# A change to a kernel

A Trainium2 kernel in raw Bass for eight cores. Each change is traced through the code before it is run; then its result is given, and at the end why.

## The inputs

From the reference program:

~~~python
D_MODEL = 1024
BATCH = 8
SEQ = 2048
DEPTH = 1
HEAD_DIM = 64
N_HEADS_A = 8
N_KV_A = 2
N_HEADS_B = 8
N_KV_B = 2
WIDTH_A = N_HEADS_A * HEAD_DIM
WIDTH_B = N_HEADS_B * HEAD_DIM
MIX_WIDTH = WIDTH_A + WIDTH_B
KV_A = N_KV_A * HEAD_DIM
KV_B = N_KV_B * HEAD_DIM
SPLIT_SIZES = (WIDTH_A, KV_A, KV_A, WIDTH_A, WIDTH_B, KV_B, KV_B, WIDTH_B)
IN_COLS = sum(SPLIT_SIZES)
Q_BLOCK = 128
WINDOW = 128
GRID_W = 64
ROPE_THETA = 10000.0
N_BUCKETS = 32
MAX_DISTANCE = 128
EPS = 1e-6
MASK_VALUE = -1e30
def setup_inputs(seed: int = 0) -> dict:
    key = jax.random.key(seed)
    ks = jax.random.split(key, 14)
    f32 = jnp.float32
    x = jax.random.normal(ks[0], (BATCH, SEQ, D_MODEL), f32)
    c = jax.random.normal(ks[1], (BATCH, D_MODEL), f32)
    w_ada = jax.random.normal(ks[2], (DEPTH, D_MODEL, 3 * D_MODEL), f32) * (0.3 * D_MODEL ** -0.5)
    b_ada = jax.random.normal(ks[3], (DEPTH, 3 * D_MODEL), f32) * 0.01
    g_pre = 1.0 + 0.05 * jax.random.normal(ks[4], (DEPTH, D_MODEL), f32)
    g_post = 1.0 + 0.05 * jax.random.normal(ks[5], (DEPTH, D_MODEL), f32)
    w_in = jax.random.normal(ks[6], (DEPTH, D_MODEL, IN_COLS), f32) * D_MODEL ** -0.5
    qn_a = 1.0 + 0.05 * jax.random.normal(ks[7], (DEPTH, HEAD_DIM), f32)
    kn_a = 1.0 + 0.05 * jax.random.normal(ks[8], (DEPTH, HEAD_DIM), f32)
    sink_b = jax.random.normal(ks[9], (DEPTH, N_HEADS_B), f32)
    w_out = jax.random.normal(ks[10], (DEPTH, MIX_WIDTH, D_MODEL), f32) * MIX_WIDTH ** -0.5
    rel_table = jax.random.normal(ks[11], (N_BUCKETS, N_HEADS_B), f32) * 0.5
    return {"x": x, "c": c, "w_ada": w_ada, "b_ada": b_ada, "g_pre": g_pre,
            "g_post": g_post, "w_in": w_in, "qn_a": qn_a, "kn_a": kn_a,
            "sink_b": sink_b, "w_out": w_out, "rel_table": rel_table}
~~~

## The kernel

This version passes the check below. Parts that the changes do not touch are left out, as marked.

~~~python
import contextlib
import numpy as np
import concourse.bass as bass
import concourse.mybir as mybir
from concourse.bass_utils import run_bass_kernel_spmd
F32 = mybir.dt.float32
BF16 = mybir.dt.bfloat16
AF = mybir.ActivationFunctionType
ALU = mybir.AluOpType
AX = mybir.AxisListType
S = 2048
D = 1024
NT = 16
KC = 8
EPS = 1e-6
N_CORES = 8
def _t5_bucket(rel):
    nb = 16
    max_exact = 8
    ret = (rel > 0).astype(np.int32) * nb
    n = np.abs(rel)
    nf = np.maximum(n, max_exact).astype(np.float32)
    large = max_exact + (np.log(nf / np.float32(max_exact)) / np.float32(np.log(128 / max_exact)) * np.float32(nb - max_exact)).astype(np.int32)
    large = np.minimum(large, nb - 1)
    return ret + np.where(n < max_exact, n, large)
def _constants():
# ... lines 27 to 34 left out
    rope = np.tile(np.concatenate([cos_a, cos_b, sin_a, sin_b], axis=1), (4, 1)).astype(np.float32)
# ... lines 36 to 46 left out
def build_program():
    nc = bass.Bass("TRN2", target_bir_lowering=False)
    def din(name, shape):
        return nc.dram_tensor(name, list(shape), F32, kind="ExternalInput").ap()
    x_d = din("x", [S, D])
    cT_d = din("cT", [128, 8])
    wada_d = din("w_ada", [D, 3 * D])
    badaT_d = din("b_adaT", [128, 24])
    bgate_d = din("b_gate", [1, D])
    gpreT_d = din("g_preT", [128, 8])
    gpost_d = din("g_post", [1, D])
    win_d = din("w_in", [D, 2560])
    gains_d = din("gains", [128, 4])
    sink_d = din("sink", [1, 8])
    rel_d = din("rel_table", [32, 8])
    wout_d = din("w_out", [D, D])
    rope_d = din("rope", [128, 192])
    onehot_d = din("onehot", [32, 512])
    madd8_d = din("madd8", [8, 512])
    cbf_d = din("cbf", [128, 384])
    out_d = nc.dram_tensor("out", [S, D], F32, kind="ExternalOutput").ap()
    scr_t = nc.dram_tensor("scr", [8, 128, 512], F32, kind="Internal")
    scr_d = scr_t.ap()
    wada_v = wada_d.rearrange("(kc p) n -> p kc n", p=128)
    win_v = win_d.rearrange("(kc p) n -> p kc n", p=128)
    wout_v = wout_d.rearrange("(kc p) n -> p kc n", p=128)
    x_v = x_d.rearrange("(b p) d -> b p d", p=128)
    out_v = out_d.rearrange("(b p) d -> b p d", p=128)
    with contextlib.ExitStack() as stack:
        TOTAL_WORDS = 52880
        big = stack.enter_context(nc.sbuf_tensor("big", [128, TOTAL_WORDS], F32))
        psum = stack.enter_context(nc.psum_tensor("psum", [128, 8, 512], F32))
        def sem(name):
            return stack.enter_context(nc.semaphore(name))
        off = [0]
        def region(words):
            o = off[0]
            off[0] += words
            return o
# ... lines 86 to 98 left out
        assert off[0] <= TOTAL_WORDS
        def f32v(o, n, parts=slice(0, 128)):
            return big[parts, o:o + n]
        def bf16v(o, nwords, parts=slice(0, 128)):
            return big[parts, o:o + nwords].bitcast(BF16)
        hT = bf16v(o_hT, 8192).rearrange("p (k t) -> p k t", k=8)
        GT = bf16v(o_G, 8192).rearrange("p (k t) -> p k t", k=8)
        QKA = bf16v(o_QKA, 5120).rearrange("p (k t) -> p k t", k=5)
        QB = bf16v(o_QB, 4096).rearrange("p (k t) -> p k t", k=4)
        KB = bf16v(o_KB, 1024)
        V = bf16v(o_V, 2048).rearrange("p (b d) -> p b d", b=16)
        BT = f32v(o_BT, 3072).rearrange("p (h j) -> p h j", h=8)
        GG = f32v(o_GG, 1024)
# ... lines 112 to 116 left out
        SLOT_KB, SLOT_QB, SLOT_GB = 7, (8, 9, 10, 11), (0, 1, 2, 3)
        SLOT_GA = (4, 5, 6, 4)
        SLOT_WO = (0, 1, 5, 6, 2, 3, 7, 8)
        sm = [o_SM]
        def small(words):
            o = sm[0]
            sm[0] += words
            return o
# ... lines 125 to 131 left out
        modT = f32v(small(16), 16)
        a1 = f32v(small(8), 8)
        ss1 = f32v(small(16), 16)
        rstd1 = f32v(small(16), 16)
# ... lines 136 to 150 left out
        NXT = len(xt)
# ... lines 152 to 162 left out
        oh = big[0:32, o_BT + 8:o_BT + 520]
        frow = big[0:8, o_BT + 520:o_BT + 1032]
        madd = big[0:8, o_BT + 1032:o_BT + 1544]
        PT = [bf16v(o_A + i * 512, 512).rearrange("p (u q) -> p u q", u=2) for i in range(4)]
        Os = f32v(o_A + 2048, 512)
        Rs = f32v(o_A + 2560, 512)
        etmp = [f32v(o_A + 3072 + i * 512, 512) for i in range(2)]
        s4 = [f32v(o_B + i * 1536, 1536).rearrange("p (h j) -> p h j", h=4) for i in range(2)]
        P4 = [bf16v(o_B + 3072 + i * 768, 768).rearrange("p (h j) -> p h j", h=4) for i in range(2)]
        PTB = [bf16v(o_B + 4608 + i * 1536, 1536).rearrange("p (b q) -> p b q", b=24) for i in range(2)]
        ytile = [f32v(o_QKA + i * 1024, 1024) for i in range(3)]
        xr = [f32v(o_QB + i * 1024, 1024) for i in range(3)]
        junk5 = PT[0]
        def bank(b, parts=slice(0, 128)):
            return psum[parts, b, :]
        def bank_bf(b):
            return psum[:, b, :].bitcast(BF16)
        lo, hi = slice(0, 64), slice(64, 128)
        d_c, d_bada, d_gpre, d_gains, d_rope = sem("d_c"), sem("d_bada"), sem("d_gpre"), sem("d_gains"), sem("d_rope")
        d_rel, d_oh, d_madd, d_sink, d_cbf = sem("d_rel"), sem("d_oh"), sem("d_madd"), sem("d_sink"), sem("d_cbf")
        d_scr, d_bt, d_bgate, d_gpost = sem("d_scr"), sem("d_bt"), sem("d_bgate"), sem("d_gpost")
        d_wada = [sem(f"d_wada{i}") for i in range(4)]
        d_wgate = sem("d_wgate")
        d_xt = [sem(f"d_xt{i}") for i in range(NXT)]
        d_wqk, d_wv = sem("d_wqk"), sem("d_wv")
        d_slot = [sem(f"d_slot{i}") for i in range(12)]
        d_wo = [sem(f"d_wo{i}") for i in range(8)]
        d_shuf = [sem(f"d_shuf{i}") for i in range(12)]
        d_ptb = [sem(f"d_ptb{i}") for i in range(2)]
        d_xr = [sem(f"d_xr{i}") for i in range(3)]
        d_out = [sem(f"d_out{i}") for i in range(3)]
        s_init, s_cexp, s_cact, s_mod, s_a1 = sem("s_init"), sem("s_cexp"), sem("s_cact"), sem("s_mod"), sem("s_a1")
        s_sq1, s_ln1, s_rstd, s_xn, s_T, s_hT = sem("s_sq1"), sem("s_ln1"), sem("s_rstd"), sem("s_xn"), sem("s_T"), sem("s_hT")
        s_rtab, s_brow, s_frow, s_nsink = sem("s_rtab"), sem("s_brow"), sem("s_frow"), sem("s_nsink")
        s_rmm, s_rsq, s_rss, s_rln, s_rrq = sem("s_rmm"), sem("s_rsq"), sem("s_rss"), sem("s_rln"), sem("s_rrq")
        s_rt, s_radd, s_rst = sem("s_rt"), sem("s_radd"), sem("s_rst")
        s_v, s_vev, s_pf, s_pfe = sem("s_v"), sem("s_vev"), sem("s_pf"), sem("s_pfe")
        s_qk, s_exp, s_pv, s_apc, s_ap = sem("s_qk"), sem("s_exp"), sem("s_pv"), sem("s_apc"), sem("s_ap")
        s_f, s_kq, s_tanh, s_gt = sem("s_f"), sem("s_kq"), sem("s_tanh"), sem("s_gt")
        s_g1, s_gr, s_g2, s_gg = sem("s_g1"), sem("s_gr"), sem("s_g2"), sem("s_gg")
        s_bqk, s_ttr, s_bts, s_bex, s_bes = sem("s_bqk"), sem("s_ttr"), sem("s_bts"), sem("s_bex"), sem("s_bes")
        s_bden, s_br, s_bn, s_bpv, s_bo = sem("s_bden"), sem("s_br"), sem("s_bn"), sem("s_bpv"), sem("s_bo")
        s_bp0 = sem("s_bp0")
        s_y, s_ysq, s_yln, s_yrstd, s_yt, s_yadd = sem("s_y"), sem("s_ysq"), sem("s_yln"), sem("s_yrstd"), sem("s_yt"), sem("s_yadd")
        def rope_banks(r):
            return (2, 3) if r % 2 == 0 else (4, 5)
        def n_rt(r):
            return 11 * (r // 3) + (0, 3, 7)[r % 3]
        pre_jobs = [("kb", 0, 0), ("qb", 0, 0), ("qb", 1, 0), ("qb", 2, 0), ("qb", 3, 0), ("kb", 0, 1)]
        itersA = [(hp, qc, kb) for hp in range(4) for qc in range(4) for kb in range(NT)]
        nA = len(itersA)
        def a_banks(i):
            return (0, 1) if i % 2 == 0 else (2, 3)
# ... lines 216 to 226 left out
        for nt in range(1, 4):
# ... lines 228 to 237 left out
        before = {}
# ... lines 239 to 241 left out
        for i, k, a, b in jobs:
            kind = "kq" if k in ("kb", "qb") else "g" if k in ("ga", "gb") else k
            number[(k, a, b)] = count.get(kind, 0)
            count[kind] = count.get(kind, 0) + 1
            if k not in ("bqk", "bpv", "g1", "g2"):
                number[("f", k, a, b)] = count.get("f", 0)
                count["f"] = count.get("f", 0) + 1
            if k == "bqk":
                before[(k, a, b)] = (last_in[6], last_in[7])
                last_in[6] = last_in[7] = (k, a, b)
            else:
                bank_of[(k, a, b)] = 6 + turn
                before[(k, a, b)] = last_in[6 + turn]
                last_in[6 + turn] = (k, a, b)
                turn = 1 - turn
        def keys(n):
            return (1 if n == 0 else 0), (2 if n == NT - 1 else 3)
        def sp_program(e):
            e.dma_start(out=c_sb, in_=cT_d).then_inc(d_c, 16)
            e.dma_start(out=badaT, in_=badaT_d).then_inc(d_bada, 16)
            e.dma_start(out=gpreT, in_=gpreT_d).then_inc(d_gpre, 16)
            for tb in range(4):
                e.dma_start(out=xt[tb], in_=x_v[tb]).then_inc(d_xt[tb], 16)
            e.dma_start(out=ropec, in_=rope_d).then_inc(d_rope, 16)
            e.dma_start(out=gains, in_=gains_d).then_inc(d_gains, 16)
            e.dma_start(out=rel33, in_=rel_d).then_inc(d_rel, 16)
            e.dma_start(out=oh, in_=onehot_d).then_inc(d_oh, 16)
            e.dma_start(out=madd, in_=madd8_d).then_inc(d_madd, 16)
            e.dma_start(out=sinkb, in_=bass.AP(sink_d.tensor, 0, [[0, 128], [1, 8]])).then_inc(d_sink, 16)
            e.wait_ge(d_wada[2], 16)
            for tb in range(4, NXT):
                e.dma_start(out=xt[tb], in_=x_v[tb]).then_inc(d_xt[tb], 16)
            for nt in range(4):
                for tb in range(NXT + 4 * nt, min(NXT + 4 * nt + 4, NT)):
                    e.wait_ge(s_xn, tb - NXT + 1)
                    e.dma_start(out=xt[tb % NXT], in_=x_v[tb]).then_inc(d_xt[tb % NXT], 16)
                for r in range(3 * nt, 3 * nt + 3):
                    sp_shuffle(e, r, nt)
                if nt == 1:
                    e.wait_ge(s_frow, 1)
                    e.dma_start(out=scr_d, in_=frow.unsqueeze(1).broadcast_to([8, 128, 512])).then_inc(d_scr, 16)
                if nt == 2:
                    e.wait_ge(d_scr, 16)
                    e.dma_start(out=BT, in_=bass.AP(scr_t, 127, [[511, 128], [65536, 8], [1, 384]])).then_inc(d_bt, 16)
            e.dma_start(out=GG[0:1, :], in_=gpost_d).then_inc(d_gpost, 16)
            for n in range(NT):
                for hb in range(2):
                    e.wait_ge(s_bn, 2 * n + hb + 1)
                    if n == 0:
                        e.wait_ge(s_bp0, hb + 1)
                    if n >= 2:
                        e.wait_ge(s_bpv, n - 1)
                    e.dma_start_transpose(out=PTB[n % 2][:, 12 * hb:12 * hb + 12, :], in_=P4[hb].rearrange("p h j -> p (h j)")).then_inc(d_ptb[hb], 16)
                if n == 11:
                    e.wait_ge(s_gt, number[("gb", 3, 3)] + 1)
                    e.dma_start(out=grow, in_=bgate_d).then_inc(d_bgate, 16)
            for tb in range(3):
                e.dma_start(out=xr[tb], in_=x_v[tb]).then_inc(d_xr[tb], 16)
            for tb in range(NT):
                e.wait_ge(s_yadd, tb + 1)
                e.dma_start(out=out_v[tb], in_=ytile[tb % 3]).then_inc(d_out[tb % 3], 16)
                if tb + 3 < NT:
                    e.dma_start(out=xr[tb % 3], in_=x_v[tb + 3]).then_inc(d_xr[tb % 3], 16)
            for i in range(3):
                e.wait_ge(d_out[i], 16 * len(range(i, NT, 3)))
        def sp_shuffle(e, r, nt):
            tsl = slice(nt * 512, (nt + 1) * 512)
            st = stage[r % 2]
            e.wait_ge(s_rst, r + 1)
            for q in range(4):
                if r % 3 == 0:
                    d0 = 64 * (q % 2) + 32 * (q // 2)
                    e.dma_start(out=QKA[d0:d0 + 32, 4, tsl], in_=st[32 * q:32 * q + 32, 0, :]).then_inc(d_shuf[r], 16)
                else:
                    for s in range(2):
                        d0 = 64 * (q // 2) + 32 * s
                        e.dma_start(out=QKA[d0:d0 + 32, 2 * (r % 3 - 1) + q % 2, tsl], in_=st[32 * q:32 * q + 32, s, :]).then_inc(d_shuf[r], 16)
        def pool_program(e):
            e.dma_start(out=cbf, in_=cbf_d).then_inc(d_cbf, 16)
            for cb in range(4):
                e.dma_start(out=wab[cb], in_=wada_v[:, :, cb * 512:(cb + 1) * 512]).then_inc(d_wada[cb], 16)
            e.dma_start(out=Wqkv[:, :, 0:640], in_=win_v[:, :, 0:640]).then_inc(d_wqk, 16)
            e.dma_start(out=Wqkv[:, :, 640:896], in_=win_v[:, :, 640:896]).then_inc(d_wv, 16)
# ... lines 325 to 327 left out
            for tab, a0 in ((cosT, 0), (sinT, 96)):
                e.tensor_tensor(out=tab.rearrange("p (r c) -> p r c", r=32), in0=ropec[:, a0:a0 + 32].unsqueeze(2).broadcast_to([128, 32, 64]),
                                in1=ropec[:, a0 + 32:a0 + 96].unsqueeze(1).broadcast_to([128, 32, 64]), op=ALU.mult).then_inc(s_rtab, 1)
            for r in range(12):
                pool_rope(e, r)
# ... lines 333 to 356 left out
        def pool_rope(e, r):
            a, b = t1[r % 2], t2[r % 2]
            e.wait_ge(s_rt, n_rt(r + 1))
            if r >= 1 and r % 3 < 2:
                e.wait_ge(s_radd, 2 * r)
            if r % 3 == 0:
                e.tensor_tensor(out=a[lo, 0, :], in0=a[lo, 0, :], in1=b[lo, 0, :], op=ALU.subtract).then_inc(s_radd, 1)
                e.wait_ge(s_radd, 2 * r + 1)
                e.tensor_tensor(out=a[hi, 0, :], in0=a[hi, 0, :], in1=b[hi, 0, :], op=ALU.add).then_inc(s_radd, 1)
            else:
                e.tensor_tensor(out=a[:, 0, :], in0=a[:, 0, :], in1=b[:, 0, :], op=ALU.subtract).then_inc(s_radd, 1)
                e.tensor_tensor(out=a[:, 1, :], in0=a[:, 1, :], in1=b[:, 1, :], op=ALU.add).then_inc(s_radd, 1)
        def pool_b_norm(e, n, hb):
            c0, c1 = keys(n)
            jsl = slice(128 * c0, 128 * c1)
            i0 = 8 * n + 4 * hb
            e.wait_ge(s_br, 2 * n + hb + 1)
            if n == 0:
                e.memset(P4[hb][:, :, 0:128], 0.0).then_inc(s_bp0, 1)
            if n >= 1:
                e.wait_ge(d_ptb[hb], 16 * n)
            e.tensor_tensor(out=P4[hb][:, :, jsl], in0=s4[hb][:, :, jsl], in1=den[:, i0:i0 + 4].unsqueeze(2).broadcast_to([128, 4, 128 * (c1 - c0)]),
                            op=ALU.mult).then_inc(s_bn, 1)
        def pe_program(e):
            e.wait_ge(d_rel, 16)
            e.wait_ge(d_oh, 16)
            e.matmul(bank(6, slice(0, 8)), rel33, oh, start=True, stop=True).then_inc(s_brow, 1)
            e.wait_ge(d_cbf, 16)
            pe_transpose(e, 0, (0, 1))
            e.wait_ge(s_cact, 4)
            for cb in range(4):
                e.wait_ge(d_wada[cb], 16)
                for j in range(4):
                    fc = cb * 4 + j
                    for kc in range(KC):
                        mm = e.matmul(bank(7)[:, fc:fc + 1], wab[cb][:, kc, j * 128:(j + 1) * 128], cact_bf[:, kc:kc + 1],
                                      start=(kc == 0), stop=(kc == KC - 1))
                mm.then_inc(s_mod, 1)
            pe_transpose(e, 0, (2, 3))
            e.wait_ge(s_frow, 1)
            for nt in range(4):
                r = 3 * nt
                pe_rope_proj(e, r, nt)
                pe_rope_proj(e, r + 1, nt)
                pe_rope_sum(e, r)
                pe_v(e, 2 * nt)
                pe_rope_proj(e, r + 2, nt)
                pe_rope_sum(e, r + 1)
                pe_v(e, 2 * nt + 1)
                if nt < 3:
                    pe_transpose(e, nt + 1, (0, 1))
                    pe_rope_sum(e, r + 2)
                    pe_transpose(e, nt + 1, (2, 3))
                else:
                    pe_pre(e, 0)
                    pe_rope_sum(e, r + 2)
                    for i in range(1, len(pre_jobs)):
                        pe_pre(e, i)
            pe_a_qk(e, 0)
            pe_a_qk(e, 1)
            for i in range(nA):
                if i + 2 < nA:
                    pe_a_qk(e, i + 2)
                pe_a_pv(e, i)
                for k, a, b in aux[i]:
                    if k == "bqk":
                        pe_b_qk(e, a, b)
                    elif k == "bpv":
                        pe_b_pv(e, a)
                    elif k == "g1":
                        pe_gate(e, a)
                    elif k == "g2":
                        pe_gate_bcast(e, a)
                    else:
                        pe_feat(e, k, a, b)
            for ch in range(8):
                e.wait_ge(d_wo[ch], 16)
            for tb in range(NT):
                pe_out(e, tb)
        def pe_transpose(e, nt, fills):
            for f in fills:
                tps = bank_bf(f % 2).rearrange("p (k t) -> p k t", k=2)
                if 4 * nt + f >= 2:
                    e.wait_ge(s_hT, 2 * (4 * nt + f - 1))
                for i in range(4):
                    e.wait_ge(s_xn, 4 * nt + i + 1)
                    for k in range(2):
                        kc = 2 * f + k
                        mm = e.transpose(tps[:, k, i * 128:(i + 1) * 128], xn[i][:, kc * 128:(kc + 1) * 128], ident_bf)
                mm.then_inc(s_T, 1)
        def pe_rope_proj(e, r, nt):
            ba, bb = rope_banks(r)
            tsl = slice(nt * 512, (nt + 1) * 512)
            if r == 0:
                e.wait_ge(d_wqk, 16)
            if r % 3 == 0:
                e.wait_ge(s_hT, 8 * (nt + 1))
            if r >= 2:
                e.wait_ge(s_rt, n_rt(r - 1))
                e.wait_ge(s_rsq, r - 1)
            if r % 3 == 0:
                cols = ((ba, 0),)
            else:
                c0 = 128 + 256 * (r % 3 - 1)
                cols = ((ba, c0), (bb, c0 + 128))
            for b, c0 in cols:
                for kc in range(KC):
                    mm = e.matmul(bank(b), Wqkv[:, kc, c0:c0 + 128], hT[:, kc, tsl], start=(kc == 0), stop=(kc == KC - 1))
            mm.then_inc(s_rmm, 1)
        def pe_rope_sum(e, r):
            e.wait_ge(s_rsq, r + 1)
            if r >= 1:
                e.wait_ge(s_rln, r)
            if r % 3 == 0:
                e.matmul(bank(6), sel_k, sq[r % 2][:, 0, :], start=True, stop=True).then_inc(s_rss, 1)
            else:
                e.matmul(bank(6), sel_q, sq[r % 2][:, 0, :], start=True, stop=False)
                e.matmul(bank(6), sel_q, sq[r % 2][:, 1, :], start=False, stop=True).then_inc(s_rss, 1)
        def pe_v(e, i):
            if i == 0:
                e.wait_ge(d_wv, 16)
                e.wait_ge(s_a1, 1)
            if i >= 1:
                e.wait_ge(s_vev, i)
            for half in range(2):
                tb = 2 * i + half
                for kc in range(KC):
                    mm = e.matmul(bank(7)[:, half * 256:(half + 1) * 256], hT[:, kc, tb * 128:(tb + 1) * 128], Wqkv[:, kc, 640:896],
                                  start=(kc == 0), stop=(kc == KC - 1))
            mm.then_inc(s_v, 1)
        def pe_pre(e, i):
            k, j, nt = pre_jobs[i]
            slot = SLOT_KB if k == "kb" else SLOT_QB[j]
            if nt == 0:
                e.wait_ge(d_slot[slot], 16)
            if i < 2:
                e.wait_ge(s_hT, 32)
            if i >= 2:
                e.wait_ge(s_pfe, i - 1)
            for kc in range(KC):
                mm = e.matmul(bank(i % 2), wslot[slot][:, kc, :], hT[:, kc, nt * 512:(nt + 1) * 512], start=(kc == 0), stop=(kc == KC - 1))
            mm.then_inc(s_pf, 1)
        def pe_a_qk(e, i):
            hp, qc, kb = itersA[i]
            sL, sU = a_banks(i)
            if hp == 0 and qc == 0 and kb % 4 == 0:
                e.wait_ge(d_shuf[3 * (kb // 4)], 64)
            if hp % 2 == 0 and kb == 0:
                e.wait_ge(d_shuf[3 * qc + 1 + hp // 2], 128)
            if i == 0:
                e.wait_ge(s_pfe, 6)
            if i == 1:
                e.wait_ge(s_rt, n_rt(11))
                e.wait_ge(s_rsq, 11)
            if i >= 2:
                e.wait_ge(s_exp, i - 1)
            qsl, ksl = slice(qc * 512, (qc + 1) * 512), slice(kb * 128, (kb + 1) * 128)
            e.matmul(bank(sL), QKA[lo, 4, ksl], QKA[lo, hp, qsl], start=True, stop=True)
            e.matmul(bank(sU), QKA[hi, 4, ksl], QKA[hi, hp, qsl], start=True, stop=True).then_inc(s_qk, 1)
# ... lines 516 to 549 left out
        def pe_feat(e, k, j, nt):
# ... lines 551 to 559 left out
            else:
                slot = SLOT_GA[j]
                if nt == 0:
                    e.wait_ge(d_slot[slot], 32 if j == 3 else 16)
            pe_wait_aux_bank(e, (k, j, nt), b)
            for kc in range(KC):
                mm = e.matmul(bank(b), wslot[slot][:, kc, :], hT[:, kc, nt * 512:(nt + 1) * 512], start=(kc == 0), stop=(kc == KC - 1))
            mm.then_inc(s_f, 1)
        def pe_gate(e, n):
            b = bank_of[("g1", n, 0)]
            e.wait_ge(d_wgate, 16 * (n + 1))
            pe_wait_aux_bank(e, ("g1", n, 0), b)
            for kc in range(KC):
                mm = e.matmul(bank(b, slice(0, 1)), cact_bf[:, kc:kc + 1], wgate[:, kc, :], start=(kc == 0), stop=(kc == KC - 1))
            mm.then_inc(s_g1, 1)
        def pe_gate_bcast(e, n):
            b = bank_of[("g2", n, 0)]
            pe_wait_aux_bank(e, ("g2", n, 0), b)
            e.wait_ge(s_gr, 2 * n + 2)
            e.matmul(bank(b), ones_f[0:1, :], grow[:, n * 512:(n + 1) * 512], start=True, stop=True).then_inc(s_g2, 1)
# ... lines 580 to 595 left out
        def pe_b_pv(e, n):
            b = bank_of[("bpv", n, 0)]
            c0, c1 = keys(n)
            pt = PTB[n % 2].rearrange("p (g u j c) q -> p g u j c q", g=2, u=2, j=2)
            pe_wait_aux_bank(e, ("bpv", n, 0), b)
            for hb in range(2):
                e.wait_ge(d_ptb[hb], 16 * (n + 1))
            for c in range(c0, c1):
                for u, parts in ((0, lo), (1, hi)):
                    mm = e.matmul(bank(b, parts), V[:, n - 1 + c, 128 + 64 * u:192 + 64 * u], pt[:, :, u, :, c, :], start=(c == c0), stop=(c == c1 - 1))
            mm.then_inc(s_bpv, 1)
        def pe_out(e, tb):
            b0 = 0 if tb % 2 == 0 else 2
            if tb % 4 == 0:
                e.wait_ge(s_ap, 6 * (13 + tb // 4))
                e.wait_ge(s_bo, min(tb + 4, NT))
            if tb < 2:
                e.wait_ge(s_exp, nA - 1 + tb)
            if tb >= 2:
                e.wait_ge(s_yt, tb - 1)
            for n in range(2):
                for ch in range(8):
                    mm = e.matmul(bank(b0 + n), GT[:, ch, tb * 128:(tb + 1) * 128], woslot[SLOT_WO[ch]][:, n * 512:(n + 1) * 512],
                                  start=(ch == 0), stop=(ch == 7))
            mm.then_inc(s_y, 1)
        def act_program(e):
            e.wait_ge(d_c, 16)
            e.activation(out=e_sb, in_=c_sb, func=AF.Exp, scale=-1.0).then_inc(s_cexp, 1)
            e.wait_ge(s_init, 6)
            act_x(e, 0)
            for nt in range(4):
                r = 3 * nt
                act_rope_sq(e, r)
                act_rope_sq(e, r + 1)
                act_rope_rq(e, r)
                if nt < 3:
                    act_x(e, nt + 1)
                act_v(e, 2 * nt)
                act_rope_sq(e, r + 2)
                act_rope_rq(e, r + 1)
                act_v(e, 2 * nt + 1)
                act_rope_rq(e, r + 2)
            for i in range(len(pre_jobs)):
                act_pre(e, i)
            for i in range(nA + 4):
                if i < nA:
                    act_a_exp(e, i)
                if 2 <= i < nA + 2:
                    for k, a, b in aux[i - 2]:
                        if k in ("ga", "gb"):
                            act_tanh(e, k, a, b)
                if 3 <= i < nA + 3:
                    for k, a, b in aux[i - 3]:
                        if k == "bqk":
                            act_b_exp(e, a, b)
            for tb in range(NT):
                b0 = 0 if tb % 2 == 0 else 2
                yps = psum[:, b0:b0 + 2, :]
                e.wait_ge(s_y, tb + 1)
                e.activation(out=junk5, in_=yps, func=AF.Square, accum_out=ss5[:, tb:tb + 1]).then_inc(s_ysq, 1)
                e.wait_ge(s_ysq, tb + 1)
                e.activation(out=rstd5[:, tb:tb + 1], in_=ss5[:, tb:tb + 1], func=AF.Ln, scale=1.0 / D, bias=4 * EPS).then_inc(s_yln, 1)
                e.wait_ge(s_yln, tb + 1)
                e.activation(out=rstd5[:, tb:tb + 1], in_=rstd5[:, tb:tb + 1], func=AF.Exp, scale=-0.5).then_inc(s_yrstd, 1)
        def act_x(e, nt):
            for tb in range(4 * nt, 4 * nt + 4):
                e.wait_ge(d_xt[tb % NXT], 16 * (tb // NXT + 1))
                if tb >= 1:
                    e.wait_ge(s_sq1, tb)
                e.activation(out=junk, in_=xt[tb % NXT], func=AF.Square, accum_out=ss1[:, tb:tb + 1]).then_inc(s_sq1, 1)
            bsl = slice(4 * nt, 4 * nt + 4)
            e.wait_ge(s_sq1, 4 * nt + 4)
            e.activation(out=rstd1[:, bsl], in_=ss1[:, bsl], func=AF.Ln, scale=1.0 / D, bias=EPS).then_inc(s_ln1, 1)
            e.wait_ge(s_ln1, nt + 1)
            e.activation(out=rstd1[:, bsl], in_=rstd1[:, bsl], func=AF.Exp, scale=-0.5).then_inc(s_rstd, 1)
        def act_rope_sq(e, r):
            ba, bb = rope_banks(r)
            e.wait_ge(s_rmm, r + 1)
            if r >= 2:
                e.wait_ge(s_rss, r - 1)
            if r % 3 == 0:
                e.activation(out=sq[r % 2][:, 0, :], in_=bank(ba), func=AF.Square).then_inc(s_rsq, 1)
            else:
                e.activation(out=sq[r % 2], in_=psum[:, ba:ba + 2, :], func=AF.Square).then_inc(s_rsq, 1)
        def act_rope_rq(e, r):
            e.wait_ge(s_rss, r + 1)
            if r >= 2:
                e.wait_ge(s_rst, r - 1)
            e.activation(out=rq[r % 2], in_=bank(6), func=AF.Ln, scale=1.0 / 64, bias=EPS).then_inc(s_rln, 1)
            e.wait_ge(s_rln, r + 1)
            e.activation(out=rq[r % 2], in_=rq[r % 2], func=AF.Exp, scale=-0.5).then_inc(s_rrq, 1)
        def act_v(e, i):
            e.wait_ge(s_v, i + 1)
            e.activation(out=V[:, 2 * i:2 * i + 2, :], in_=bank(7).rearrange("p (b d) -> p b d", b=2), func=AF.Copy).then_inc(s_vev, 1)
        def act_pre(e, i):
            k, j, nt = pre_jobs[i]
            tsl = slice(nt * 512, (nt + 1) * 512)
            e.wait_ge(s_pf, i + 1)
            if i == 0:
                e.wait_ge(s_xn, NT)
            e.activation(out=KB[:, tsl] if k == "kb" else QB[:, j, tsl], in_=bank(i % 2), func=AF.Copy).then_inc(s_pfe, 1)
        def act_a_exp(e, i):
            sL, sU = a_banks(i)
            e.wait_ge(s_qk, i + 1)
            if i == 0:
                e.wait_ge(s_rt, n_rt(12))
            if i >= 4:
                e.wait_ge(s_pv, i - 3)
            e.activation(out=PT[i % 4], in_=psum[:, sL:sL + 2, :], func=AF.Exp, scale=0.125).then_inc(s_exp, 1)
        def act_tanh(e, k, j, nt):
            m = number[(k, j, nt)]
            e.wait_ge(s_f, number[("f", k, j, nt)] + 1)
            if m >= 2:
                e.wait_ge(s_gt, m - 1)
            e.activation(out=etmp[m % 2], in_=bank(bank_of[(k, j, nt)]), func=AF.Tanh, scale=0.5).then_inc(s_tanh, 1)
        def act_b_exp(e, n, j):
            hb, jj = j // 2, j % 2
# ... lines 713 to 720 left out
            if jj == 1:
                e.wait_ge(s_bts, 2 * n + hb + 1)
                e.activation(out=es[:, i0:i0 + 4], in_=es[:, i0:i0 + 4], func=AF.Exp).then_inc(s_bes, 1)
        def dve_program(e):
            e.memset(ones_bf, 1.0).then_inc(s_init, 1)
            e.memset(ones_f, 1.0).then_inc(s_init, 1)
            e.memset(ss1, 0.0).then_inc(s_init, 1)
            e.memset(ss5, 0.0).then_inc(s_init, 1)
            e.memset(den, 0.0).then_inc(s_init, 1)
            e.memset(nm, 0.0).then_inc(s_init, 1)
            e.wait_ge(s_cexp, 1)
            e.tensor_scalar(out=e_sb, in0=e_sb, scalar1=1.0, scalar2=1.0, op0=ALU.add, op1=ALU.mult).then_inc(s_cact, 1)
            e.wait_ge(s_cact, 1)
            e.reciprocal(out=e_sb, in_=e_sb).then_inc(s_cact, 1)
            e.wait_ge(s_cact, 2)
            e.tensor_tensor(out=cact_f, in0=c_sb, in1=e_sb, op=ALU.mult).then_inc(s_cact, 1)
            e.wait_ge(s_cact, 3)
            e.tensor_copy(out=cact_bf, in_=cact_f).then_inc(s_cact, 1)
            dve_xn(e, 0)
            e.wait_ge(d_sink, 16)
            e.tensor_scalar(out=nsink, in0=sinkb, scalar1=-1.0, scalar2=1.0, op0=ALU.mult, op1=ALU.mult).then_inc(s_nsink, 1)
            e.wait_ge(s_brow, 1)
            e.wait_ge(d_madd, 16)
            e.scalar_tensor_tensor(out=frow, in0=bank(6, slice(0, 8)), scalar=8.0, in1=madd, op0=ALU.mult, op1=ALU.add).then_inc(s_frow, 1)
            e.wait_ge(s_mod, 4)
            e.wait_ge(d_bada, 16)
            e.wait_ge(d_gpre, 16)
            e.tensor_tensor(out=modT, in0=bank(7)[:, 0:16], in1=badaT[:, 0:16], op=ALU.add).then_inc(s_a1, 1)
            e.wait_ge(s_a1, 1)
            e.scalar_tensor_tensor(out=a1, in0=modT[:, 8:16], scalar=1.0, in1=gpreT, op0=ALU.add, op1=ALU.mult).then_inc(s_a1, 1)
            e.wait_ge(s_a1, 2)
            e.wait_ge(d_gains, 16)
            dve_hT(e, 0)
            for nt in range(4):
                r = 3 * nt
                dve_rope_t(e, r, nt)
                dve_rope_t(e, r + 1, nt)
                dve_rope_out(e, r)
                if nt < 3:
                    dve_xn(e, nt + 1)
                dve_rope_t(e, r + 2, nt)
                dve_rope_out(e, r + 1)
                if nt < 3:
                    dve_hT(e, nt + 1)
                dve_rope_out(e, r + 2)
            e.wait_ge(s_rst, 12)
            e.wait_ge(d_shuf[10], 128)
            e.wait_ge(d_shuf[11], 128)
            e.wait_ge(d_bt, 16)
            e.wait_ge(s_nsink, 1)
            for i in range(nA + 6):
                g, kb = i // NT, i % NT
                if i < nA and kb == NT - 1:
                    dve_a_copy(e, g)
                if i < nA:
                    for k, a, b in aux[i]:
                        if k == "bqk":
                            dve_b_scores(e, a, b)
                        elif k == "bpv":
# ... lines 780 to 784 left out
                        elif k in ("kb", "qb"):
                            dve_kq(e, k, a, b)
                        else:
                            dve_gt(e, k, a, b)
                if g >= 1 and kb < 4:
# ... lines 790 to 792 left out
                if 5 <= i < nA + 5:
                    for k, a, b in aux[i - 5]:
                        if k == "bqk" and b % 2 == 1:
                            dve_b_den(e, a, b // 2)
            for tb in range(NT):
                b0 = 0 if tb % 2 == 0 else 2
                yi = tb % 3
                e.wait_ge(s_yrstd, tb + 1)
                if tb >= 3:
                    e.wait_ge(d_out[yi], 16 * (tb // 3))
                e.scalar_tensor_tensor(out=ytile[yi].rearrange("p (u q) -> p u q", u=2), in0=psum[:, b0:b0 + 2, :], scalar=rstd5[:, tb:tb + 1],
                                       in1=GG.rearrange("p (u q) -> p u q", u=2), op0=ALU.mult, op1=ALU.mult).then_inc(s_yt, 1)
                e.wait_ge(s_yt, tb + 1)
                e.wait_ge(d_xr[yi], 16 * (tb // 3 + 1))
                e.tensor_tensor(out=ytile[yi], in0=ytile[yi], in1=xr[yi], op=ALU.add).then_inc(s_yadd, 1)
        def dve_xn(e, nt):
            e.wait_ge(s_rstd, nt + 1)
            if nt >= 1:
                e.wait_ge(s_T, 4 * nt)
            for i in range(4):
                tb = 4 * nt + i
                e.tensor_scalar_mul(out=xn[i], in0=xt[tb % NXT], scalar1=rstd1[:, tb:tb + 1]).then_inc(s_xn, 1)
        def dve_hT(e, nt):
            for kc in range(KC):
                if kc % 2 == 0:
                    e.wait_ge(s_T, 4 * nt + kc // 2 + 1)
                src = bank_bf((kc // 2) % 2).rearrange("p (k t) -> p k t", k=2)
                e.tensor_scalar(out=hT[:, kc, nt * 512:(nt + 1) * 512], in0=src[:, kc % 2, :], scalar1=a1[:, kc:kc + 1], scalar2=modT[:, kc:kc + 1],
                                op0=ALU.mult, op1=ALU.add).then_inc(s_hT, 1)
        def dve_rope_t(e, r, nt):
            ba, bb = rope_banks(r)
            tsl = slice(nt * 512, (nt + 1) * 512)
            a, b = t1[r % 2], t2[r % 2]
            e.wait_ge(s_rsq, r + 1)
            if r == 0:
                e.wait_ge(s_rtab, 2)
            if r >= 2:
                e.wait_ge(s_rst, r - 1)
            if r % 3 == 0:
                g = gains[:, 2:3]
                e.scalar_tensor_tensor(out=a[:, 0, :], in0=bank(ba), scalar=g, in1=cosT[:, tsl], op0=ALU.mult, op1=ALU.mult).then_inc(s_rt, 1)
                e.scalar_tensor_tensor(out=b[lo, 0, :], in0=bank(ba, hi), scalar=g[hi], in1=sinT[hi, tsl], op0=ALU.mult, op1=ALU.mult).then_inc(s_rt, 1)
                e.scalar_tensor_tensor(out=b[hi, 0, :], in0=bank(ba, lo), scalar=g[lo], in1=sinT[lo, tsl], op0=ALU.mult, op1=ALU.mult).then_inc(s_rt, 1)
            else:
                gf, gs = gains[:, 0:1], gains[:, 1:2]
                e.scalar_tensor_tensor(out=a[:, 0, :], in0=bank(ba), scalar=gf, in1=cosT[:, tsl], op0=ALU.mult, op1=ALU.mult).then_inc(s_rt, 1)
                e.scalar_tensor_tensor(out=b[:, 0, :], in0=bank(bb), scalar=gs, in1=sinT[:, tsl], op0=ALU.mult, op1=ALU.mult).then_inc(s_rt, 1)
                e.scalar_tensor_tensor(out=a[:, 1, :], in0=bank(bb), scalar=gs, in1=cosT[:, tsl], op0=ALU.mult, op1=ALU.mult).then_inc(s_rt, 1)
                e.scalar_tensor_tensor(out=b[:, 1, :], in0=bank(ba), scalar=gf, in1=sinT[:, tsl], op0=ALU.mult, op1=ALU.mult).then_inc(s_rt, 1)
        def dve_rope_out(e, r):
            e.wait_ge(s_radd, 2 * r + 2)
            e.wait_ge(s_rrq, r + 1)
            if r >= 2:
                e.wait_ge(d_shuf[r - 2], 64 if (r - 2) % 3 == 0 else 128)
            if r % 3 == 0:
                e.tensor_tensor(out=stage[r % 2][:, 0, :], in0=t1[r % 2][:, 0, :], in1=rq[r % 2], op=ALU.mult).then_inc(s_rst, 1)
            else:
                e.tensor_tensor(out=stage[r % 2], in0=t1[r % 2], in1=rq[r % 2].unsqueeze(1).broadcast_to([128, 2, 512]), op=ALU.mult).then_inc(s_rst, 1)
        def dve_a_copy(e, g):
            e.wait_ge(s_pv, NT * (g + 1))
            if g >= 1:
                e.wait_ge(s_ap, 6 * g)
            e.tensor_copy(out=Rs, in_=bank(OB2)).then_inc(s_apc, 1)
            e.tensor_copy(out=Os, in_=bank(OB1)).then_inc(s_apc, 1)
        def dve_a_recip(e, g, k):
            qsl = slice(128 * k, 128 * k + 128)
            if k == 0:
                e.wait_ge(s_apc, 2 * g + 2)
            e.reciprocal(out=Rs[:, qsl], in_=Rs[:, qsl]).then_inc(s_ap, 1)
        def dve_a_post(e, g):
            hp, qc = g // 4, g % 4
            qsl = slice(qc * 512, (qc + 1) * 512)
            e.wait_ge(s_ap, 6 * g + 4)
            e.wait_ge(s_gt, number[("ga", hp, qc)] + 1)
            e.tensor_tensor(out=Rs, in0=Rs, in1=GT[:, hp, qsl], op=ALU.mult).then_inc(s_ap, 1)
            e.wait_ge(s_ap, 6 * g + 5)
            e.tensor_tensor(out=GT[:, hp, qsl], in0=Os, in1=Rs, op=ALU.mult).then_inc(s_ap, 1)
        def dve_kq(e, k, j, nt):
            tsl = slice(nt * 512, (nt + 1) * 512)
            e.wait_ge(s_f, number[("f", k, j, nt)] + 1)
            e.tensor_copy(out=KB[:, tsl] if k == "kb" else QB[:, j, tsl], in_=bank(bank_of[(k, j, nt)])).then_inc(s_kq, 1)
        def dve_gt(e, k, j, nt):
            m = number[(k, j, nt)]
            ch = j if k == "ga" else 4 + j
            e.wait_ge(s_tanh, m + 1)
            e.scalar_tensor_tensor(out=GT[:, ch, nt * 512:(nt + 1) * 512], in0=etmp[m % 2], scalar=1.0, in1=bank(bank_of[(k, j, nt)]),
                                   op0=ALU.add, op1=ALU.mult).then_inc(s_gt, 1)
        def dve_gate_row(e, n):
            nsl = slice(n * 512, (n + 1) * 512)
            e.wait_ge(d_bgate, 16)
            e.wait_ge(d_gpost, 16)
            e.wait_ge(s_g1, n + 1)
            e.tensor_tensor(out=grow[:, nsl], in0=bank(bank_of[("g1", n, 0)], slice(0, 1)), in1=grow[:, nsl], op=ALU.add).then_inc(s_gr, 1)
            e.wait_ge(s_gr, 2 * n + 1)
            e.tensor_tensor(out=grow[:, nsl], in0=grow[:, nsl], in1=GG[0:1, nsl], op=ALU.mult).then_inc(s_gr, 1)
        def dve_gate_copy(e, n):
            e.wait_ge(s_g2, n + 1)
            e.tensor_copy(out=GG[:, n * 512:(n + 1) * 512], in_=bank(bank_of[("g2", n, 0)])).then_inc(s_gg, 1)
        def dve_b_scores(e, n, j):
# ... lines 892 to 897 left out
            for u in range(2):
                h = 2 * u + jj
                col = 4 * hb + h
                e.tensor_tensor_reduce(out=s4[hb][:, h, jsl], in0=bank(6 + u)[:, 0:128 * (c1 - c0)], in1=BT[:, col, jsl], scale=-0.125,
                                       scalar=nsink[:, col:col + 1], op0=ALU.add, op1=ALU.min, accum_out=nm[:, 8 * n + col:8 * n + col + 1]).then_inc(s_ttr, 1)
            if jj == 1:
                i0 = 8 * n + 4 * hb
                e.wait_ge(s_ttr, 2 * (4 * n + j) + 2)
                e.tensor_tensor(out=es[:, i0:i0 + 4], in0=nm[:, i0:i0 + 4], in1=sinkb[:, 4 * hb:4 * hb + 4], op=ALU.add).then_inc(s_bts, 1)
        def dve_b_den(e, n, hb):
            i0 = 8 * n + 4 * hb
            k = 2 * n + hb
            e.wait_ge(s_bex, 4 * k + 4)
            e.wait_ge(s_bes, k + 1)
            e.tensor_tensor(out=den[:, i0:i0 + 4], in0=den[:, i0:i0 + 4], in1=es[:, i0:i0 + 4], op=ALU.add).then_inc(s_bden, 1)
            e.wait_ge(s_bden, k + 1)
            e.reciprocal(out=den[:, i0:i0 + 4], in_=den[:, i0:i0 + 4]).then_inc(s_br, 1)
        def dve_b_out(e, n):
            nsl = slice(128 * n, 128 * (n + 1))
            e.wait_ge(s_bpv, n + 1)
            if n % 4 == 0:
                e.wait_ge(s_gt, number[("gb", 3, n // 4)] + 1)
            e.tensor_tensor(out=GT[:, 4:8, nsl], in0=bank(bank_of[("bpv", n, 0)]).rearrange("p (j q) -> p j q", j=4), in1=GT[:, 4:8, nsl],
                            op=ALU.mult).then_inc(s_bo, 1)
        with nc.Block() as block:
            @block.sync
            def _(e):
                sp_program(e)
            @block.gpsimd
            def _(e):
                pool_program(e)
            @block.tensor
            def _(e):
                pe_program(e)
            @block.scalar
            def _(e):
                act_program(e)
            @block.vector
            def _(e):
                dve_program(e)
    mybir.codegen_inst_isa_subclasses(nc)
    return nc
def _host_inputs(x, c, w_ada, b_ada, g_pre, g_post, w_in, qn_a, kn_a, sink_b, w_out, rel_table):
# ... lines 941 to 968 left out
    gains[:, 0] = np.tile(qn[first], 4)
    gains[:, 1] = np.tile(qn[second], 4)
# ... lines 971 to 993 left out
_NC_CACHE = {}
def kernel(x, c, w_ada, b_ada, g_pre, g_post, w_in, qn_a, kn_a, sink_b, w_out, rel_table):
    in_maps = _host_inputs(x, c, w_ada, b_ada, g_pre, g_post, w_in, qn_a, kn_a, sink_b, w_out, rel_table)
    if "nc" not in _NC_CACHE:
        _NC_CACHE["nc"] = build_program()
    nc = _NC_CACHE["nc"]
    res = run_bass_kernel_spmd(nc, in_maps, core_ids=list(range(N_CORES)))
    out = np.stack([np.asarray(r["out"], np.float32) for r in res.results], axis=0)
    return out
~~~

## The check

Each version is built for the chip and then run in the instruction-level simulator with its race detector on. The run must end, and the outputs must be finite and agree with the reference within bounds. A version can fail by a data race, a semaphore race, a deadlock, NaN or inf, wrong values, a read of memory that it has not written, or a refusal by the build. The simulator fills memory that was never written with NaN and refuses most reads of bytes that still belong to an earlier tile.

## Change 1, to the kernel above

~~~diff
--- before.py
+++ after.py
@@ -65,6 +65,7 @@
     madd8_d = din("madd8", [8, 512])
     cbf_d = din("cbf", [128, 384])
     out_d = nc.dram_tensor("out", [S, D], F32, kind="ExternalOutput").ap()
+    row_t = nc.dram_tensor("row", [8, 512], F32, kind="Internal")
     scr_t = nc.dram_tensor("scr", [8, 128, 512], F32, kind="Internal")
     scr_d = scr_t.ap()
     wada_v = wada_d.rearrange("(kc p) n -> p kc n", p=128)
@@ -180,7 +181,7 @@
         lo, hi = slice(0, 64), slice(64, 128)
         d_c, d_bada, d_gpre, d_gains, d_rope = sem("d_c"), sem("d_bada"), sem("d_gpre"), sem("d_gains"), sem("d_rope")
         d_rel, d_oh, d_madd, d_sink, d_cbf = sem("d_rel"), sem("d_oh"), sem("d_madd"), sem("d_sink"), sem("d_cbf")
-        d_scr, d_bt, d_bgate, d_gpost = sem("d_scr"), sem("d_bt"), sem("d_bgate"), sem("d_gpost")
+        d_row, d_scr, d_bt, d_bgate, d_gpost = sem("d_row"), sem("d_scr"), sem("d_bt"), sem("d_bgate"), sem("d_gpost")
         d_wada = [sem(f"d_wada{i}") for i in range(4)]
         d_wgate = sem("d_wgate")
         d_xt = [sem(f"d_xt{i}") for i in range(NXT)]
@@ -268,19 +269,21 @@
             e.dma_start(out=oh, in_=onehot_d).then_inc(d_oh, 16)
             e.dma_start(out=madd, in_=madd8_d).then_inc(d_madd, 16)
             e.dma_start(out=sinkb, in_=bass.AP(sink_d.tensor, 0, [[0, 128], [1, 8]])).then_inc(d_sink, 16)
-            e.wait_ge(d_wada[2], 16)
+            e.wait_ge(d_wada[1], 16)
+            e.wait_ge(s_frow, 1)
+            e.dma_start(out=row_t.ap(), in_=frow).then_inc(d_row, 16)
             for tb in range(4, NXT):
                 e.dma_start(out=xt[tb], in_=x_v[tb]).then_inc(d_xt[tb], 16)
+            e.wait_ge(d_row, 16)
             for nt in range(4):
-                for tb in range(NXT + 4 * nt, min(NXT + 4 * nt + 4, NT)):
+                for tb in (range(NXT, 15), range(15, 16), (), ())[nt]:
                     e.wait_ge(s_xn, tb - NXT + 1)
                     e.dma_start(out=xt[tb % NXT], in_=x_v[tb]).then_inc(d_xt[tb % NXT], 16)
                 for r in range(3 * nt, 3 * nt + 3):
                     sp_shuffle(e, r, nt)
-                if nt == 1:
-                    e.wait_ge(s_frow, 1)
-                    e.dma_start(out=scr_d, in_=frow.unsqueeze(1).broadcast_to([8, 128, 512])).then_inc(d_scr, 16)
                 if nt == 2:
+                    e.dma_start(out=scr_d, in_=bass.AP(row_t, 0, [[512, 8], [0, 128], [1, 512]])).then_inc(d_scr, 16)
+                if nt == 3:
                     e.wait_ge(d_scr, 16)
                     e.dma_start(out=BT, in_=bass.AP(scr_t, 127, [[511, 128], [65536, 8], [1, 384]])).then_inc(d_bt, 16)
             e.dma_start(out=GG[0:1, :], in_=gpost_d).then_inc(d_gpost, 16)
@@ -397,21 +400,21 @@
             for nt in range(4):
                 r = 3 * nt
                 pe_rope_proj(e, r, nt)
+                if nt < 3:
+                    pe_transpose(e, nt + 1, (0, 1))
                 pe_rope_proj(e, r + 1, nt)
                 pe_rope_sum(e, r)
-                pe_v(e, 2 * nt)
+                if nt < 3:
+                    pe_transpose(e, nt + 1, (2, 3))
                 pe_rope_proj(e, r + 2, nt)
                 pe_rope_sum(e, r + 1)
+                pe_v(e, 2 * nt)
                 pe_v(e, 2 * nt + 1)
-                if nt < 3:
-                    pe_transpose(e, nt + 1, (0, 1))
-                    pe_rope_sum(e, r + 2)
-                    pe_transpose(e, nt + 1, (2, 3))
-                else:
+                if nt == 3:
                     pe_pre(e, 0)
-                    pe_rope_sum(e, r + 2)
-                    for i in range(1, len(pre_jobs)):
-                        pe_pre(e, i)
+                pe_rope_sum(e, r + 2)
+            for i in range(1, len(pre_jobs)):
+                pe_pre(e, i)
             pe_a_qk(e, 0)
             pe_a_qk(e, 1)
             for i in range(nA):
@@ -622,17 +625,20 @@
             e.wait_ge(d_c, 16)
             e.activation(out=e_sb, in_=c_sb, func=AF.Exp, scale=-1.0).then_inc(s_cexp, 1)
             e.wait_ge(s_init, 6)
-            act_x(e, 0)
+            act_x(e, 0, (0, 1, 2, 3))
+            act_x(e, 1, (0, 1, 2, 3))
             for nt in range(4):
                 r = 3 * nt
                 act_rope_sq(e, r)
                 act_rope_sq(e, r + 1)
                 act_rope_rq(e, r)
-                if nt < 3:
-                    act_x(e, nt + 1)
-                act_v(e, 2 * nt)
+                if nt < 2:
+                    act_x(e, nt + 2, (0, 1))
                 act_rope_sq(e, r + 2)
                 act_rope_rq(e, r + 1)
+                act_v(e, 2 * nt)
+                if nt < 2:
+                    act_x(e, nt + 2, (2, 3))
                 act_v(e, 2 * nt + 1)
                 act_rope_rq(e, r + 2)
             for i in range(len(pre_jobs)):
@@ -657,17 +663,19 @@
                 e.activation(out=rstd5[:, tb:tb + 1], in_=ss5[:, tb:tb + 1], func=AF.Ln, scale=1.0 / D, bias=4 * EPS).then_inc(s_yln, 1)
                 e.wait_ge(s_yln, tb + 1)
                 e.activation(out=rstd5[:, tb:tb + 1], in_=rstd5[:, tb:tb + 1], func=AF.Exp, scale=-0.5).then_inc(s_yrstd, 1)
-        def act_x(e, nt):
-            for tb in range(4 * nt, 4 * nt + 4):
+        def act_x(e, nt, tiles):
+            for i in tiles:
+                tb = 4 * nt + i
                 e.wait_ge(d_xt[tb % NXT], 16 * (tb // NXT + 1))
                 if tb >= 1:
                     e.wait_ge(s_sq1, tb)
                 e.activation(out=junk, in_=xt[tb % NXT], func=AF.Square, accum_out=ss1[:, tb:tb + 1]).then_inc(s_sq1, 1)
-            bsl = slice(4 * nt, 4 * nt + 4)
-            e.wait_ge(s_sq1, 4 * nt + 4)
-            e.activation(out=rstd1[:, bsl], in_=ss1[:, bsl], func=AF.Ln, scale=1.0 / D, bias=EPS).then_inc(s_ln1, 1)
-            e.wait_ge(s_ln1, nt + 1)
-            e.activation(out=rstd1[:, bsl], in_=rstd1[:, bsl], func=AF.Exp, scale=-0.5).then_inc(s_rstd, 1)
+            if tiles[-1] == 3:
+                bsl = slice(4 * nt, 4 * nt + 4)
+                e.wait_ge(s_sq1, 4 * nt + 4)
+                e.activation(out=rstd1[:, bsl], in_=ss1[:, bsl], func=AF.Ln, scale=1.0 / D, bias=EPS).then_inc(s_ln1, 1)
+                e.wait_ge(s_ln1, nt + 1)
+                e.activation(out=rstd1[:, bsl], in_=rstd1[:, bsl], func=AF.Exp, scale=-0.5).then_inc(s_rstd, 1)
         def act_rope_sq(e, r):
             ba, bb = rope_banks(r)
             e.wait_ge(s_rmm, r + 1)
@@ -750,18 +758,21 @@
             e.scalar_tensor_tensor(out=a1, in0=modT[:, 8:16], scalar=1.0, in1=gpreT, op0=ALU.add, op1=ALU.mult).then_inc(s_a1, 1)
             e.wait_ge(s_a1, 2)
             e.wait_ge(d_gains, 16)
-            dve_hT(e, 0)
+            dve_hT(e, 0, (0, 1, 2, 3))
+            dve_xn(e, 1)
             for nt in range(4):
                 r = 3 * nt
                 dve_rope_t(e, r, nt)
+                if nt < 3:
+                    dve_hT(e, nt + 1, (0, 1))
                 dve_rope_t(e, r + 1, nt)
+                if nt < 3:
+                    dve_hT(e, nt + 1, (2, 3))
                 dve_rope_out(e, r)
-                if nt < 3:
-                    dve_xn(e, nt + 1)
                 dve_rope_t(e, r + 2, nt)
                 dve_rope_out(e, r + 1)
-                if nt < 3:
-                    dve_hT(e, nt + 1)
+                if nt < 2:
+                    dve_xn(e, nt + 2)
                 dve_rope_out(e, r + 2)
             e.wait_ge(s_rst, 12)
             e.wait_ge(d_shuf[10], 128)
@@ -812,13 +823,14 @@
             for i in range(4):
                 tb = 4 * nt + i
                 e.tensor_scalar_mul(out=xn[i], in0=xt[tb % NXT], scalar1=rstd1[:, tb:tb + 1]).then_inc(s_xn, 1)
-        def dve_hT(e, nt):
-            for kc in range(KC):
-                if kc % 2 == 0:
-                    e.wait_ge(s_T, 4 * nt + kc // 2 + 1)
-                src = bank_bf((kc // 2) % 2).rearrange("p (k t) -> p k t", k=2)
-                e.tensor_scalar(out=hT[:, kc, nt * 512:(nt + 1) * 512], in0=src[:, kc % 2, :], scalar1=a1[:, kc:kc + 1], scalar2=modT[:, kc:kc + 1],
-                                op0=ALU.mult, op1=ALU.add).then_inc(s_hT, 1)
+        def dve_hT(e, nt, fills):
+            for f in fills:
+                src = bank_bf(f % 2).rearrange("p (k t) -> p k t", k=2)
+                e.wait_ge(s_T, 4 * nt + f + 1)
+                for k in range(2):
+                    kc = 2 * f + k
+                    e.tensor_scalar(out=hT[:, kc, nt * 512:(nt + 1) * 512], in0=src[:, k, :], scalar1=a1[:, kc:kc + 1], scalar2=modT[:, kc:kc + 1],
+                                    op0=ALU.mult, op1=ALU.add).then_inc(s_hT, 1)
         def dve_rope_t(e, r, nt):
             ba, bb = rope_banks(r)
             tsl = slice(nt * 512, (nt + 1) * 512)
~~~

### Trace

1. Hunks in order.
- A new DRAM tensor `row_t` [8, 512] and a new semaphore `d_row`.
- SP waits for `d_wada[1]` instead of `d_wada[2]`, and also for `s_frow`. It stores `frow` to `row_t`, loads xt[4..NXT-1], then waits for `d_row`.
- SP's later x tiles use `(range(NXT, 15), range(15, 16), (), ())`. The `scr` store moves to nt=2 and reads `row_t`; the `BT` load moves to nt=3.
- PE puts transposes of nt+1 (banks 0, 1) between the projections. Both `pe_v` calls follow `pe_rope_sum(r+1)`.
- ACT runs batches 0 and 1 of `act_x` first, then halves of batch nt+2. `act_v` moves.
- DVE splits `dve_hT` by fill and runs `dve_xn` one block earlier.

2. Is the row path written before it is read? `frow` is written by the DVE instruction that increments `s_frow`, and SP waits for 1 before `e.dma_start(out=row_t.ap(), in_=frow)`. Both shapes are [8, 512]. SP then waits `d_row` >= 16, so the bytes have landed before the `scr` store is issued. By the Trainium skill's DMA page the full increment of 16 is what means landed, and queue order alone would not be enough. The source pattern [[512,8],[0,128],[1,512]] ends at 7*512+511 = 4095, the last element of `row_t`. Its zero step is on the source, which may repeat. `d_scr` is waited at nt=3 before the `BT` load reads `scr_t`. Ordered throughout.

3. `BT` covers `oh`, `frow` and `madd` (o_BT+8 to o_BT+1544). Does its load overtake a reader? PE reads `oh` before `s_brow`; DVE reads `madd` and writes `frow` before `s_frow`; the row DMA has read `frow` before `d_row`. SP has waited for the last two, and `s_frow` follows `s_brow`. The load itself is later than before, after `s_rst` 12. The score code starts behind `e.wait_ge(d_bt, 16)`. No gap here.

4. Can the new early SP wait block? `s_frow` needs `dve_xn(0)`, hence `act_x(0)`, which uses xt[0..3], loaded before the wait. `d_rel`, `d_oh`, `d_madd` and `d_sink` are also issued before it. On PE the `s_brow` matmul is first. ACT's `act_x(1)` waits for tiles 4..7, but only after publishing `s_rstd` 1. DVE reaches `frow` without needing `act_x(1)`. There is no cycle.

5. x tiles: NXT's value is left out. If it is 8, nt=0 loads 8..14 with `s_xn` waits 1..7, and 15 waits for 8; `dve_xn(1)` gives 8 before the DVE loop. If it is 11, nt=0 loads 11..14 with waits 1..4, and 15 waits for 5, the same division as the old ranges. A slot's reuse waits for its DVE reader, and that reader follows ACT's Square through `s_rstd`. Each `d_xt` therefore has its second increment after its first was waited for. The `d_wada[1]` wait marks a DMA landing and not PE's use of `wab`, so it never released `wab` for reuse. The unseen xt addresses limit this point slightly.

6. PE transposes against `dve_hT`, with F = 4nt+f and the wait `s_hT` >= 2(F-1).
- First trip, block 1: F=4 waits 6 and F=5 waits 8, both supplied by `dve_hT(0)`. F=6 waits 10 and F=7 waits 12, supplied by `dve_hT(1, (0, 1))`, which DVE runs right after `dve_rope_t(0)`. That needs `s_rsq` 1 and `s_rtab`, not PE's later work.
- Middle trip, block 2: F=8 waits 14, F=9 16, F=10 18, F=11 20; fills (0, 1) give 20.
- Last, block 3: F=12..15 wait 22, 24, 26, 28; fills (0, 1) give 28.
Each wait is the full consumption of fill F-2, the previous user of that bank. DVE waits `s_T` 4nt+f+1 before reading. Banks 0 and 1 are free of conflict.

7. Does DVE deadlock with PE at fills (2, 3)? DVE first runs `dve_rope_t(r+1)`, needing `s_rsq` r+2, which needs projection r+1. PE issues that projection before the (2, 3) transposes. For r+1=4 the projection waits `s_rt` n_rt(3) = 11 and `s_rsq` 3, both from block 0. At the next block projection 3 waits `s_hT` 16, complete in block 0. The path is open.

8. xn reuse: `dve_xn(1)` waits `s_T` 4, already needed by `dve_hT(0)`. In block 0 `dve_xn(2)` waits `s_T` 8, PE's block-1 transposes, issued before projection 2. In block 1 `dve_xn(3)` waits 12. PE's block-2 transposes need `s_xn` 12, from `dve_xn(2)`, which precedes `dve_rope_out(2)`. So no xn tile is overwritten under a transpose.

9. Does `dve_xn(2)` wait on something behind itself? It needs `s_rstd` 3, so ACT's `act_x(2, (2, 3))`, after `act_v(0)`. `s_v` 1 comes from PE after `pe_rope_sum(1)`, which needs `s_rsq` 2 and `s_rln` 1. None of these needs `dve_rope_out(2)`. For block 1 ACT needs tile 15, loaded by SP after shuffles 0..2, which need `s_rst` 3 from block 0. DVE passes `dve_rope_out(2)` at the end of block 0, before entering block 1. This closes too.

10. ACT order and rope buffers: `act_rope_sq(r+2)` waits `s_rss` r+1, which is sum r, issued by PE before projection r+2. `act_rope_rq(r+2)` waits `s_rst` r+1, from `dve_rope_out(r)`. `act_rope_rq(r+1)` waits `s_rst` r, from the previous block. `pe_rope_sum(r+2)` waits `s_rln` r+2, from `act_rope_rq(r+1)`, which ACT issues before `act_v(2nt)`. Bank 7: `pe_v(2nt+1)` waits `s_vev` 2nt+1, before ACT reaches the second `act_v`. The half calls of `act_x` still chain `s_sq1` tile by tile, and Ln runs only if `tiles[-1] == 3`, after `s_sq1` 4nt+4. Counts 4, 8, 12, 16 are met.

11. The tail: PE's `pe_pre(0)` still precedes `pe_rope_sum(11)`, and `s_hT` 32 is complete in block 2. The remaining `pe_pre` calls follow in the old order. SP's nt=3 shuffles need `s_rst` 12, then `d_scr`, then `BT`; DVE waits `d_bt` only after its own rope work. Pool's slot loads (part of pool_program) are left out, so their waits cannot be matched against the new order. Every printed counter keeps its meaning and total.

12. No printed line yields a fault. The riskiest new access is the `scr` store from `row_t`, closed by `e.wait_ge(d_row, 16)`; next is the interleaved bank 0/1 refill, closed by `e.wait_ge(s_hT, 2 * (4 * nt + f - 1))`. The residue is aliasing in the omitted address map and Pool's omitted waits. The forecast is a pass.

Verdict before the run: it passes the check (chance of passing: 89 in 100).

### Result

The version passed the check. It also gave the right result on a Trainium2 chip.

## Why change 1 passed

A near version deadlocked:

~~~text
DeadlockException: Deadlock detected!
simulate(): machine quiescent with 5 timeline(s) still parked — deadlock:
  Core 0: DVE waits for ACT, ACT waits for SP, SP waits for DVE.
  Core 0: DVE is stuck at I-5983 (EventSemaphore, just before kernel.py:825): s_rstd (Sem176) is 2 and must be >= 3. ACT I-4565 (Activation, kernel.py:678) would add 1, but comes 6 instructions after I-4559, where ACT is stuck; 1 more instruction would add to it.
  Core 0: ACT is stuck at I-4559 (EventSemaphore, just before kernel.py:672): d_xt4 (Sem124) is 16 and must be >= 32. SP I-98 (DMACopy, kernel.py:281) would add 16, but comes 10 instructions after I-88, where SP is stuck.
[cut]
~~~

From that version to this one:

~~~diff
--- before.py
+++ after.py
@@ -277,5 +277,5 @@
             e.wait_ge(d_row, 16)
             for nt in range(4):
-                for tb in (range(NXT, 11), range(11, 15), range(15, 16), ())[nt]:
+                for tb in (range(NXT, 15), range(15, 16), (), ())[nt]:
                     e.wait_ge(s_xn, tb - NXT + 1)
                     e.dma_start(out=xt[tb % NXT], in_=x_v[tb]).then_inc(d_xt[tb % NXT], 16)
~~~

The fragile place is SP's single in-order stream, where x loads sit behind shuffles. In block 0 DVE runs `dve_xn(e, nt + 2)` before `dve_rope_out(e, r + 2)`. So `s_rstd` 3, and with it tiles 8 to 11, must not wait for shuffle 2, which needs `s_rst` 3.

The message fixes the omitted size. ACT stands at `d_xt4` >= 32, six instructions before the Exp that makes `s_rstd` 3. Of tiles 8 to 11 only the last has its wait that near, so the tile is 11, and 11 % NXT = 4 gives NXT = 7. The near version's `range(11, 15)` put tile 11 in nt=1, behind shuffles 0 to 2. SP's eleven instructions from I-88 to I-98 match the wait for `s_rst` 3, eight shuffle DMAs, the `s_xn` wait and the load. DVE waits for `s_rstd` 3 before the output that would release SP: a cycle.

In this version `range(NXT, 15)` issues tiles 7 to 14 before any shuffle. Their waits are `s_xn` 1 to 8, all from `dve_xn(0)` and `dve_xn(1)`, ahead of DVE's rope loop. Tile 15 needs `s_xn` 9 from `dve_xn(2)` and is used only by batch 3, in block 1, after `s_rst` 3. The rule comes from the code and the message: a load must not queue behind a wait whose increment needs that load.

The trace in hindsight. The forecast was right. Step 9 did most: it ordered tile 15 against `s_rst` 3 and `dve_rope_out(2)`. It did not ask where tiles 8 to 11 stand in SP's stream; only step 5's ranges cover them. Step 5 guessed NXT as 8 or 11; the near message gives 7, so nt=0 loads 7 to 14 with waits 1 to 8, and tile 15 waits for 9. Step 12 named the `scr` store from `row_t` and the bank refill as riskiest, while the demonstrated risk was the load split. The pass settles the doubts about xt addresses and Pool's omitted waits for this version.

To carry over. When a producer batch is moved ahead of an output on one engine, list the loads that batch needs and check that none stands, on its issuing queue, behind a wait for that output.
